# A change to a kernel

A Trainium2 kernel in raw Bass. Each change is traced through the code before it is run; then its result is given, and at the end why.

## The inputs

From the reference program:

~~~python
D_MODEL = 1024
BATCH = 1
SEQ = 1024
DEPTH = 1
DEC_BATCH = 8
DEC_SEQ = 1
PAST_LEN = 8192
PAGE_SIZE = 128
HGRN_HEADS = 4
HGRN_DK = 128
HGRN_DV = 128
HGRN_KEY_WIDTH = HGRN_HEADS * HGRN_DK
HGRN_VAL_WIDTH = HGRN_HEADS * HGRN_DV
CHUNK = 32
CONV_WIDTH = 512
CONV_K = 3
IN_WIDTH = 2 * HGRN_KEY_WIDTH + 2 * HGRN_VAL_WIDTH + 3 * CONV_WIDTH + 2 * D_MODEL
N_EXPERTS = 64
TOP_K = 8
N_GROUPS = 8
TOPK_GROUPS = 4
EXPERT_FF = 256
SHARED_FF = 256
ROUTED_SCALE = 2.5
MOE_BLOCK = 128
NORM_EPS = 1e-6
kernel_name = "hgrn2_shortconv_moe_adaln_decode_step"
_drawn_inputs = setup_inputs
def setup_inputs(seed: int = 0) -> dict:
    key = jax.random.key(seed)
    ks = jax.random.split(key, 32)
    nrm = lambda k, shape, scale: jax.random.normal(k, shape, jnp.float32) * scale
    D = D_MODEL
    return {
        "x_prompt": nrm(ks[0], (BATCH, SEQ, D), 1.0),
        "x_sample": nrm(ks[1], (DEC_BATCH, DEC_SEQ, D), 1.0),
        "state_hgrn": nrm(ks[2], (DEPTH, DEC_BATCH, HGRN_HEADS, HGRN_DK, HGRN_DV), 0.3),
        "state_conv": nrm(ks[3], (DEPTH, DEC_BATCH, CONV_K - 1, CONV_WIDTH), 1.0),
        "c_prompt": nrm(ks[4], (BATCH, D), 1.0),
        "c_sample": nrm(ks[5], (DEC_BATCH, D), 1.0),
        "w_ada": nrm(ks[6], (DEPTH, D, 6 * D), 0.5 * D ** -0.5),
        "b_ada": nrm(ks[7], (DEPTH, 6 * D), 0.02),
        "norm_mix_g": 1.0 + nrm(ks[8], (DEPTH, D), 0.02),
        "norm_ffn_g": 1.0 + nrm(ks[9], (DEPTH, D), 0.02),
        "w_in": nrm(ks[10], (DEPTH, D, IN_WIDTH), D ** -0.5),
        "lb_logits": nrm(ks[11], (DEPTH + 1, HGRN_KEY_WIDTH), 0.3),
        "hgrn_norm_g": 1.0 + nrm(ks[12], (DEPTH, HGRN_HEADS, HGRN_DV), 0.02),
        "conv_w": nrm(ks[13], (DEPTH, CONV_K, CONV_WIDTH), CONV_K ** -0.5),
        "conv_b": nrm(ks[14], (DEPTH, CONV_WIDTH), 0.02),
        "w_out_hgrn": nrm(ks[15], (DEPTH, HGRN_VAL_WIDTH, D), HGRN_VAL_WIDTH ** -0.5),
        "w_out_conv": nrm(ks[16], (DEPTH, CONV_WIDTH, D), CONV_WIDTH ** -0.5),
        "w_o": nrm(ks[17], (DEPTH, D, D), D ** -0.5),
        "w_router": nrm(ks[18], (DEPTH, D, N_EXPERTS), D ** -0.5),
        "router_bias": nrm(ks[19], (DEPTH, N_EXPERTS), 0.01),
        "w_exp_gate": nrm(ks[20], (DEPTH, N_EXPERTS, D, EXPERT_FF), D ** -0.5),
        "w_exp_up": nrm(ks[21], (DEPTH, N_EXPERTS, D, EXPERT_FF), D ** -0.5),
        "w_exp_down": nrm(ks[22], (DEPTH, N_EXPERTS, EXPERT_FF, D), EXPERT_FF ** -0.5),
        "w_sh_gate": nrm(ks[23], (DEPTH, D, SHARED_FF), D ** -0.5),
        "w_sh_up": nrm(ks[24], (DEPTH, D, SHARED_FF), D ** -0.5),
        "w_sh_down": nrm(ks[25], (DEPTH, SHARED_FF, D), SHARED_FF ** -0.5),
        "final_norm_g": 1.0 + nrm(ks[26], (D,), 0.02),
    }
def setup_inputs(seed=0):
    import zlib
    import numpy as np
    out = dict(_drawn_inputs(seed))
    spreads = {}
    factors = {'hgrn_norm_g': 6.661, 'conv_b': 5.257, 'final_norm_g': 2.766}
    for name, (base, spread) in spreads.items():
        noise = np.random.default_rng([zlib.crc32(name.encode()), seed]).standard_normal(out[name].shape)
        drawn = base * np.exp(spread * noise) if base else spread * noise
        out[name] = __import__('jax').numpy.asarray(drawn.astype(out[name].dtype))
    for name, factor in factors.items():
        out[name] = (out[name] * factor).astype(out[name].dtype)
    return out
~~~

## The kernel

This version passes the check below. Parts that the changes do not touch are left out, as marked.

~~~python
import math
from contextlib import ExitStack
import numpy as np
import concourse.bass as bass
from concourse import mybir
ALU = mybir.AluOpType
ACT = mybir.ActivationFunctionType
AX = mybir.AxisListType
F32 = mybir.dt.float32
F32R = mybir.dt.float32r
BF16 = mybir.dt.bfloat16
F16 = mybir.dt.float16
I32 = mybir.dt.int32
U32 = mybir.dt.uint32
P = 128
D = 1024
KD = D // P
T = 1024
NS = 8
TT = T + NS
TILES = T // P + 1
PIECE = TT // 3
PIECES = TT // PIECE
H = 4
HK = 128
W = 512
CH = W // P
CHUNK = 32
CPG = P // CHUNK
GROUPS = T // P
E = 64
EG = 8
FF = 256
TOPK, TOPG = 8, 4
SCALE = 2.5
EPS = 1e-6
ROW0 = 1
ROWS = ROW0 + TT
LAST_ROW = ROWS - 1
XW = D + E
ITEMS = 2 * E
GRP = E // EG
CROWS = 32
# ... lines 44 to 50 stand in the diff
WHOLE = 12582912.0
COLUMNS = (4, 5, 6, 3, 0, 1, 2)
def rows_of(t):
    return P if t < TILES - 1 else NS
class Steps:
    def __init__(self, eng, sem):
        self.eng, self.sem, self.n, self.shift = eng, sem, 0, 0
    def run(self, ins):
        ins.then_inc(self.sem, 1)
        self.n += 1
    def settle(self):
        self.eng.wait_ge(self.sem, self.shift + self.n)
    def link(self, ins):
        self.run(ins)
        self.settle()
    def enter(self, i, per):
        self.at, self.per = self.n, per
        self.shift = i * per
    def leave(self, times):
        assert self.n - self.at == self.per, (self.n - self.at, self.per)
        self.shift = 0
        self.n = self.at + self.per * times
def layer(nc, a, o):
    with ExitStack() as top:
        stages = [top.enter_context(ExitStack()), top.enter_context(ExitStack())]
        held, past = [], []
        def sem(name):
            held.append(stages[0].enter_context(nc.semaphore(name)))
            return held[-1]
        def next_stage():
            stages[1].close()
            stages.reverse()
            past[:] = held
            held.clear()
        def tidy(pool):
            for s in past:
                pool.sem_clear(s)
        def sb(name, shape, dt=F32, ctx=top, side=None):
            return ctx.enter_context(nc.sbuf_tensor(name, shape, dt, side=side))
        banks = [top.enter_context(nc.psum_tensor(f"bank{i}", [P, 512], F32)) for i in range(8)]
        mod_d = nc.dram_tensor("mod_d", [NS + 1, 6 * D], F32).ap()
        gates_d = nc.dram_tensor("gates_d", [2 * KD, P, TT], F32).ap()
        g_d = nc.dram_tensor("g_d", [CH, P, TT], F32).ap().rearrange("c p t -> p c t")
        b_d = nc.dram_tensor("b_d", [CH, P, TT], F32).ap().rearrange("c p t -> p c t")
        x2_d = nc.dram_tensor("x2_d", [TT, D], F32).ap()
        xe_d = nc.dram_tensor("xe_d", [ROWS, XW], F32).ap()
        acc_d = nc.dram_tensor("acc_d", [ROWS, D], F32).ap()
        ident = sb("ident", [P, P])
        eps = sb("eps", [P, 1])
        trunk = top.enter_context(ExitStack())
        at = -(-nc.sbuf_base // 32) * 32
        hT = sb("hT", [P, KD, TT], ctx=trunk)
        hT_hi = nc.alloc_sbuf_tensor_at("hT_hi", [P, KD, TT], F32R, offset=at)
        assert nc.sbuf_base == at + KD * TT * 4
        NPAR = KD + 2 * CH + H + 3 * CH + CH
        par = sb("par", [P, NPAR], ctx=trunk)
        cT = sb("cT", [P, KD, CROWS], ctx=trunk)
        x_p = a["x_prompt"].rearrange("b t d -> (b t) d")
        x_s = a["x_sample"].rearrange("b t d -> (b t) d")
        def x_rows(t):
            return x_p[t * P:(t + 1) * P, :] if t < TILES - 1 else x_s
        w_in = a["w_in"].rearrange("l (k p) n -> p (l k) n", p=P)
        split = top.enter_context(ExitStack())
        hT_lo = sb("hT_lo", [P, KD, TT], F32R, split, "right")
        w_raw = sb("w_raw", [P, KD, P], F32, split, "right")
        early = top.enter_context(ExitStack())
        w_hi = [sb("w_hi0", [P, 2, KD, P], F32R, early, "right")]
        w_lo = [sb("w_lo0", [P, 2, KD, P], F32R, early, "right")]
        ada_v = a["w_ada"].rearrange("l (k p) n -> p (l k) n", p=P)
        b_ada_v = a["b_ada"].rearrange("l (n j c) -> l j n c", j=4, c=P)
        mod_v = mod_d.rearrange("r (n j c) -> r j n c", j=4, c=P)
        def condition(pe, bank, w):
            for k in range(KD):
                for j in range(4):
                    last = pe.matmul(bank[j * CROWS:(j + 1) * CROWS, 0:P], cT[:, k, :], w[:, k, j * P:(j + 1) * P],
                                     start=(k == 0), stop=(k == KD - 1))
            return last
        with ExitStack() as c1:
            par_rows = sb("par_rows", [NPAR, P], ctx=c1)
            c_rows = sb("c_rows", [NS + 1, D], ctx=c1)
# ... lines 131 to 152 left out
            with nc.Block() as block:
# ... lines 154 to 275 left out
                def _(dve):
# ... lines 277 to 291 left out
                    dve.sem_inc(par_T, 1)
# ... lines 293 to 382 left out
        with ExitStack() as c5:
            def far(name, shape, dt=F32):
                return sb(name, shape, dt, c5, "right")
            wdn = far("wexp_down", [P, RING, FF // P, D])
            wexp = far("wexp", [P, RING, 2, KD * FF])
            table = far("table", [1, ITEMS + AHEAD, 3], I32)
            starts = far("starts", [1, E], I32)
            total = far("total", [1, 1], I32)
            lists = far("lists", [P, ITEMS + AHEAD], U32)
            ix = [far(f"ix{b}", [P, 1], U32) for b in range(RING)]
            xg = nc.alloc_sbuf_tensor_at("xg", [P, ROOMS, XW], F32, offset=at)
            next_stage()
            up_in = [top.enter_context(nc.semaphore(f"up_in{i}")) for i in range(RING)]
            down_in = top.enter_context(nc.semaphore("down_in"))
            gat = [top.enter_context(nc.semaphore(f"gat{b}")) for b in range(RING)]
            routing(nc, tidy, a, sb, sem, banks, ident, hT, xe_d, acc_d, table, starts, total, lists, ix, xg, gat, wexp, wdn,
# ... lines 399 to 401 left out
            experts(nc, tidy, a, sb, sem, banks, ident, xe_d, acc_d, table, starts, total, lists, ix, xg, gat, wexp, wdn, up_in,
                    down_in, o, eps, x2_d, mod_d)
def project_in(nc, tidy, a, ctx, sb, sem, banks, par, ident, w_in, hT_hi, hT_lo, qT, fT, gT, bT, vv, u_end, raw, w_hi, w_lo,
# ... lines 405 to 417 left out
    passed = sem("w_passed")
# ... lines 419 to 426 left out
    with nc.Block() as block:
# ... lines 428 to 443 left out
        def _(pool):
            tidy(pool)
            pool.sem_inc(hi_ok, 1)
# ... lines 447 to 449 left out
            with pool.Fori(1, PASSES) as i:
                for c in range(CH):
                    pool.wait_ge(raw_in, i * (16 * CH) + 16 * c)
                    pool.wait_ge(w_used, i * CH + c + 1)
                    pool.sem_inc(passed, 1)
                    pool.tensor_copy(w_hi[c // 2][:, c % 2], raw[:]).then_inc(hi_ok, 1)
        @block.tensor
        def _(pe):
            pe.sem_inc(w_used, CH)
# ... lines 459 to 497 left out
        def _(act):
            act.sem_inc(ps_read, NB)
# ... lines 500 to 525 left out
        def _(dve):
# ... lines 527 to 532 left out
            dve.sem_inc(lb_ok, 1)
# ... lines 534 to 558 left out
            dve.sem_inc(w_ready, 1)
# ... lines 560 to 575 left out
            for c in range(CH):
                short_conv(c)
                if c == CH - 1:
                    dve.sem_inc(yb_ok, 1)
# ... lines 580 to 587 left out
def token_mixers(nc, tidy, a, o, sb, sem, banks, par, ident, eps, w_in, gates_d, hT_hi, hT_lo, qT, fT, gT, bT, vv, u_end, raw, g_d,
                 b_d, spilled, O_HG, load_branch):
    GA = 7 * W
    with ExitStack() as ctx:
# ... lines 592 to 611 left out
        def round_gate(pool, tile, j):
            pool.wait_ge(wg_in, tile * 16)
            pool.wait_ge(gate_ps, (tile - 1) * PIECES)
            pool.sem_inc(rounding, 1)
# ... lines 616 to 623 left out
        def store_gate(pool, tile):
# ... lines 625 to 628 left out
            for n in range(PIECES):
                pool.wait_ge(gate_out[n], tile * 16 + 16)
                pool.sem_inc(gate_free, 1)
# ... lines 632 to 660 left out
        passed = sem("mk_passed")
# ... lines 662 to 681 left out
        with nc.Block() as block:
            @block.gpsimd
            def _(pool):
# ... lines 685 to 700 left out
                pool.sem_inc(gate_read, 1)
                pool.sem_inc(gate_free, PIECES)
# ... lines 703 to 745 left out
            def _(dve):
# ... lines 747 to 749 left out
                def prepare(g, b):
# ... lines 751 to 764 left out
                    dve.sem_inc(qk_ok, 1)
# ... lines 766 to 768 left out
                def finish(g, b, ahead):
                    dve.wait_ge(att_ps, g + 1)
                    dve.sem_inc(passed, 1)
# ... lines 772 to 775 left out
                    for j in range(CPG):
# ... lines 777 to 784 left out
                        if j >= CPG - 2:
                            dve.sem_inc(S_ok, 1)
# ... lines 787 to 793 left out
            def _(pe):
                for ahead_by_one in (am_ok, kR_ok, S_ok, o_ok, o_ps, turned_ok):
                    pe.sem_inc(ahead_by_one, 1)
# ... lines 797 to 1018 left out
def merge(nc, tidy, a, sb, sem, banks, gates_d, yaT, ybT, m_hi, m_lo, wo_raw, wo_in, condition, ada_v, b_ada_v, mod_v,
          wo, gate, w_ok, load, w01, w01_ok, mod_out):
    with ExitStack() as ctx:
# ... lines 1022 to 1032 left out
        with nc.Block() as block:
# ... lines 1034 to 1099 left out
            def _(dve):
                dve.sem_inc(free, 3)
                dve.sem_inc(mod_ok, 2)
# ... lines 1103 to 1110 left out
                def pair_of_tiles(i, amid=None):
                    for r in range(2 * PIECES):
# ... lines 1113 to 1123 left out
                        dve.sem_inc(free, 1)
# ... lines 1125 to 1288 left out
def routing(nc, tidy, a, sb, sem, banks, ident, hT, xe_d, acc_d, table, starts, total, lists, ix, xg, gat, wexp, wdn, up_in,
            down_in):
    with ExitStack() as ctx:
# ... lines 1292 to 1327 left out
        past = tile("past", [E, ITEMS + AHEAD], BF16)
        iota = tile("iota", [P, ITEMS + AHEAD])
# ... lines 1330 to 1344 left out
        ix_ok, hot_ok, worth_ok, ids_ps = (sem("s5" + n) for n in "ix ho wo id".split())
        pieces = [(f, n) for f in range(FF // P) for n in range(PIECES)]
        FULL = TILES - 1
        with nc.Block() as block:
# ... lines 1349 to 1375 left out
            def _(pool):
# ... lines 1377 to 1382 left out
                pool.iota(iota[:], [[1, ITEMS + AHEAD]], base=0, channel_multiplier=0,
# ... lines 1384 to 1405 left out
                for b in range(2):
                    pool.wait_ge(ix_ok, b + 1)
                    pool.indirect_dma_start(out=xg[:, b, 0:XW], out_offset=None, in_=xe_d,
                                            in_offset=bass.IndirectOffsetOnAxis(ap=ix[b][:, 0:1], axis=0),
                                            bounds_check=LAST_ROW, oob_is_err=False).then_inc(gat[b], 16)
            CONST = 11
            @block.tensor
            def _(pe):
# ... lines 1414 to 1455 left out
                n = ITEMS + AHEAD
# ... lines 1457 to 1523 left out
            def _(dve):
# ... lines 1525 to 1572 left out
                dve.sem_inc(wt_ok, 1)
# ... lines 1574 to 1579 left out
                dve.sem_inc(nb_ok, 1)
# ... lines 1581 to 1604 left out
                dve.tensor_scalar(past[:], iota[0:E, 0:ITEMS + AHEAD], nb[:, 2:3], None, ALU.is_ge).then_inc(past_ok, 1)
# ... lines 1606 to 1618 left out
                n = ITEMS + AHEAD
# ... lines 1620 to 1623 left out
                s.run(dve.tensor_copy(lists[:, ITEMS:], idle[:].to_broadcast([P, AHEAD])))
# ... lines 1625 to 1630 left out
                for b in range(RING):
                    dve.tensor_copy(ix[b][:], lists[:, b:b + 1]).then_inc(ix_ok, 1)
# ... lines 1633 to 1646 left out
def experts(nc, tidy, a, sb, sem, banks, ident, xe_d, acc_d, table, starts, total, lists, ix, xg, gat, wexp, wdn, up_in, down_in,
            o, eps, x2_d, mod_d):
    with ExitStack() as ctx:
# ... lines 1650 to 1666 left out
        wcol = tile("wcol", [P, RING])
# ... lines 1668 to 1670 left out
        (ix_ok, ixs_ok, x_tp, xhi_ok, xlo_ok, wc_ok, whi_ok, wlo_ok, gu_ps, sg_ok, h_ok, h_tp, h0hi_ok, h0lo_ok, h1_ok, dhi_ok,
         dlo_ok, d0_ps, dn_ps, ob_ok, up_ok, pad_ok) = (sem("s6" + n) for n in names)
        passed = sem("s6passed")
# ... lines 1674 to 1678 left out
        def blocks(eng, body):
            with eng.Fori(0, ITEMS // SPAN) as span:
                with eng.If(entry(eng, span * SPAN, 0, E) < E):
                    with eng.Fori(0, SPAN // RING) as part:
                        for q in range(RING):
                            i = span * SPAN + part * RING + q
# ... lines 1685 to 1689 left out
        def blocks_done(eng):
            return eng.value_load(total[0:1, 0:1], min_val=E, max_val=ITEMS)
        last = Final(nc, a, o, sem, banks, ident, eps, wexp, acc_d, kept_in, w_at)
        def down_first(e):
            return wdn[:, bass.ds(e & (RING - 1), 1), 0, :].rearrange("p a n -> p (a n)")
        def gathered(i, q, ahead):
            return (i - q) * 4 + 16 * ((q + ahead) // RING + 1)
        with nc.Block() as block:
            @block.sync
            def _(sp):
                def blocks_to(e):
                    return sp.value_load(starts[0:1, bass.ds(e, 1)], min_val=1, max_val=ITEMS)
                def landed_up(slot, round_):
                    sp.wait_ge(up_in[slot], 64 * round_ + 64)
                    sp.sem_inc(up_ok, 1)
                def next_up(part, g):
                    at, slot = part * EG + g, g % RING
                    sp.wait_ge(wlo_ok, blocks_to(at - 3) * 2)
                    load_up(sp, a, wexp, expert_at(part, g), slot, up_in[slot])
                def next_down(part, g):
                    at, slot = part * EG + g, g % RING
                    before = blocks_to(at - 3)
                    sp.wait_ge(down_in, 32 * at)
                    sp.wait_ge(dn_ps, before)
                    sp.wait_ge(dlo_ok, before)
                    load_down(sp, a, wdn, expert_at(part, g), slot, down_in)
                landed_up(0, 0)
                landed_up(1, 0)
                for e in range(2, RING):
                    load_up(sp, a, wexp, expert_at(0, e), e, up_in[e])
                    sp.wait_ge(down_in, 32 * e)
                    load_down(sp, a, wdn, expert_at(0, e), e, down_in)
                for e in range(2, RING):
                    landed_up(e, 0)
                for j in range(RING, EG):
                    next_up(0, j)
                    if j > RING:
                        landed_up(j - 1 - RING, 1)
                next_down(0, RING)
                with sp.Fori(1, GRP) as part:
                    for g in range(EG):
                        next_down(part - (0 if g >= 3 else 1), (g - 3) % EG)
                        next_up(part, g)
                        if g in (0, RING):
                            landed_up(RING - 1, part * 2 - 1 + g // RING)
                        else:
                            landed_up((g - 1) % RING, part * 2 + g // RING)
                landed_up(RING - 1, E // RING - 1)
                for g in range(EG - 3, EG):
                    next_down(GRP - 1, g)
                for slot in range(2):
                    sp.wait_ge(wlo_ok, blocks_to(E - 3 + slot) * 2)
                    for t in range(4 * slot, 4 * slot + 4):
                        sp.dma_start(kept_tile(wexp, t), x2_d[t * P:(t + 1) * P, :]).then_inc(kept_in, 16)
                sp.wait_ge(wlo_ok, blocks_to(E - 1) * 2)
                sp.dma_start(kept_tile(wexp, TILES - 1)[0:NS, :], x2_d[T:, :]).then_inc(kept_in, 16)
                sp.dma_start(kept_tile(wexp, TILES), mod_d[NS:NS + 1, 5 * D:].to_broadcast([P, D])).then_inc(kept_in, 16)
                sp.dma_start(kept_tile(wexp, TILES + 1)[0:NS, :], mod_d[0:NS, 5 * D:]).then_inc(kept_in, 16)
                sp.dma_start(kept_tile(wexp, TILES + 2), a["final_norm_g"].rearrange("(a n) -> a n", a=1).to_broadcast([P, D])
                             ).then_inc(kept_in, 16)
                sp.wait_ge(down_in, 32 * E)
                sp.wait_ge(kept_in, 16 * (TILES + 3))
                n = blocks_done(sp)
                sp.wait_ge(wlo_ok, n * 2 + 5)
                sp.sem_inc(ended, 1)
                sp.wait_ge(gu_ps, n + 1)
                sp.sem_inc(ended, 1)
                sp.wait_ge(dn_ps, n)
                sp.sem_inc(ended, 1)
                sp.wait_ge(added[0], ((n + 1) >> 1) * 16 + 16)
                sp.sem_inc(passed, 1)
                sp.wait_ge(added[1], (n >> 1) * 16 + 16)
                sp.sem_inc(ended, 1)
                last.sync(sp)
            @block.gpsimd
            def _(pool):
                pool.memset(none[:], 0.0).then_inc(pad_ok, 1)
                pool.wait_ge(pad_ok, 1)
                for c in range(2):
                    pool.dma_start(acc_d[0:ROW0, c * (D // 2):(c + 1) * (D // 2)].rearrange("t (j n) -> t j n", j=2),
                                   none[:].unsqueeze(1).to_broadcast([ROW0, 2, D // 4])).then_inc(added[c], 16)
                tidy(pool)
                def gather(j, q):
                    pool.indirect_dma_start(out=xg[:, q % ROOMS, 0:XW], out_offset=None, in_=xe_d,
                                            in_offset=bass.IndirectOffsetOnAxis(ap=ix[q][:, 0:1], axis=0),
                                            bounds_check=LAST_ROW, oob_is_err=False).then_inc(gat[q], 16)
# ... lines 1776 to 1787 stand in the diff
                    pool.wait_ge(ixs_ok, i + 1)
                    pool.wait_ge(added[1 - b], ((entry(pool, i, 2, ITEMS) + b) >> 1) * 16 + 16)
                    pool.sem_inc(passed, 1)
                    pool.indirect_dma_start(out=acc_d, out_offset=bass.IndirectOffsetOnAxis(ap=ixs[b][:, 0:1], axis=0),
                                            in_=ob[:, b, :], in_offset=None, bounds_check=LAST_ROW, oob_is_err=False,
                                            compute_op=ALU.add).then_inc(added[b], 16)
                blocks(pool, block_of)
                n = blocks_done(pool)
                pool.wait_ge(added[0], ((n + 1) >> 1) * 16 + 16)
                pool.sem_inc(passed, 1)
                pool.wait_ge(added[1], (n >> 1) * 16 + 16)
                for q in range(RING):
                    pool.wait_ge(gat[q], 16 * ((n + AHEAD + RING - 1 - q) // RING))
            @block.tensor
            def _(pe):
                def turn(j, q, here):
                    pe.wait_ge(gat[q], here)
                    if j is not 0:
                        pe.wait_ge(xlo_ok, 2 * j)
                    for k in range(KD):
                        last = pe.transpose(banks[1 + k // 4][:, (k % 4) * P:(k % 4 + 1) * P], xg[:, q % ROOMS, k * P:(k + 1) * P],
                                            ident[:])
                    last.then_inc(x_tp, 1)
                def up(j, b):
                    pe.wait_ge(xlo_ok, 2 * j + 2)
                    pe.wait_ge(wlo_ok, 2 * j + 2)
                    for k in range(KD):
                        for n, (stat, mov) in enumerate(((x_hi, w_hi), (x_hi, w_lo), (x_lo, w_hi))):
                            last = pe.matmul(banks[0][:].rearrange("p (g n) -> p g n", g=2), stat[:, b, k, :],
                                             mov[:, b, :, k * FF:(k + 1) * FF], start=(k == 0 and n == 0),
                                             stop=(k == KD - 1 and n == 2))
                    last.then_inc(gu_ps, 1)
                pe.sem_inc(ob_ok, 2)
                turn(0, 0, 16)
                turn(1, 1, 16)
                up(0, 0)
                def block_of(i, q):
                    b = q % 2
                    e = entry(pe, i, 1, E - 1)
                    pe.wait_ge(h_ok, i + 1)
                    for f in range(FF // P):
                        last = pe.transpose(banks[3][:, f * P:(f + 1) * P], hh[:].rearrange("p (n f) -> p f n", f=FF // P)[:, f, :], ident[:])
                    last.then_inc(h_tp, 1)
                    turn(i + 2, (q + 2) % RING, gathered(i, q, 2))
                    up(i + 1, 1 - b)
                    slot = e & (RING - 1)
                    pe.wait_ge(ob_ok, 2 * i + 2)
                    pe.wait_ge(h0lo_ok, i + 1)
                    pe.wait_ge(dlo_ok, i + 1)
                    for half in range(2):
                        for n, (stat, mov) in enumerate(((h0_hi, d0_hi), (h0_hi, d0_lo), (h0_lo, d0_hi))):
                            last = pe.matmul(banks[4 + half][:], stat[:], mov[:, half * 512:half * 512 + 512], start=(n == 0),
                                             stop=False)
                    last.then_inc(d0_ps, 1)
                    pe.wait_ge(h1_ok, i + 1)
                    pe.wait_ge(down_in, e * 32 + 32)
                    for half in range(2):
                        last = pe.matmul(banks[4 + half][:], h1[:],
                                         wdn[:, bass.ds(slot, 1), 1, half * 512:half * 512 + 512].rearrange("p a n -> p (a n)"),
# ... lines 1847 to 1852 stand in the diff
                pe.wait_ge(kept_in, 16 * (TILES + 3))
                last.tensor(pe)
            @block.scalar
            def _(act):
                def take(j, b):
                    act.wait_ge(x_tp, j + 1)
                    for half in range(2):
                        act.activation(x_hi[:, b, 4 * half:4 * half + 4, :].rearrange("p k n -> p (k n)"),
                                       banks[1 + half][:], ACT.Copy).then_inc(xhi_ok, 1)
                def round_weights(j, b, amid=None):
                    e = entry(act, j, 1, E - 1)
                    act.wait_ge(up_ok, e + 1)
                    for g in range(2):
                        if g and amid:
                            amid()
                        act.activation(w_hi[:, b, g, :],
                                       wexp[:, bass.ds(e & (RING - 1), 1), g, :].rearrange("p a n -> p (a n)"),
                                       ACT.Copy).then_inc(whi_ok, 1)
                def round_down(j):
                    e = entry(act, j, 1, E - 1)
                    act.wait_ge(down_in, e * 32 + 32)
                    if j is not 0:
                        act.wait_ge(d0_ps, j)
                    act.sem_inc(passed, 1)
                    act.activation(d0_hi[:], down_first(e), ACT.Copy).then_inc(dhi_ok, 1)
                def gate(j):
                    act.wait_ge(gu_ps, j + 1)
                    act.activation(sg[:], banks[0][:, 0:FF], ACT.Silu).then_inc(sg_ok, 1)
                take(0, 0)
                round_weights(0, 0)
                take(1, 1)
                round_weights(1, 1)
                round_down(0)
                gate(0)
                round_weights(2, 0)
                def block_of(i, q):
                    b = q % 2
                    act.wait_ge(h_tp, i + 1)
                    act.activation(h1[:], banks[3][:, P:FF], ACT.Copy).then_inc(h1_ok, 1)
                    act.activation(h0_hi[:], banks[3][:, 0:P], ACT.Copy).then_inc(h0hi_ok, 1)
                    take(i + 2, b)
                    gate(i + 1)
                    round_weights(i + 3, 1 - b, lambda: round_down(i + 1))
                    act.wait_ge(dn_ps, i + 1)
                    act.wait_ge(wc_ok, i + 1)
                    act.wait_ge(ixs_ok, i + 1)
                    for half in range(2):
                        act.activation(ob[:, b, 512 * half:512 * half + 512], banks[4 + half][:], ACT.Copy,
                                       scale=wcol[:, q:q + 1]).then_inc(ob_ok, 1)
                blocks(act, block_of)
                last.scalar(act)
            @block.vector
            def _(dve):
                def take(j, b):
                    for half in range(2):
                        at = slice(4 * half, 4 * half + 4)
                        dve.wait_ge(xhi_ok, 2 * j + half + 1)
                        dve.tensor_tensor(x_lo[:, b, at, :].rearrange("p k n -> p (k n)"), banks[1 + half][:],
                                          x_hi[:, b, at, :].rearrange("p k n -> p (k n)"), ALU.subtract).then_inc(xlo_ok, 1)
                def weight(e, q, here):
                    dve.wait_ge(gat[q], here)
                    dve.sem_inc(passed, 1)
                    dve.tensor_copy(wcol[:, q:q + 1], xg[:, q % ROOMS, bass.ds(e + D, 1)]).then_inc(wc_ok, 1)
                def rest_of_weights(e, j, b, g):
                    dve.wait_ge(whi_ok, 2 * j + g + 1)
                    dve.tensor_tensor(w_lo[:, b, g, :],
                                      wexp[:, bass.ds(e & (RING - 1), 1), g, :].rearrange("p a n -> p (a n)"),
                                      w_hi[:, b, g, :], ALU.subtract).then_inc(wlo_ok, 1)
                def rest_of_down(e, j):
                    dve.wait_ge(dhi_ok, j + 1)
                    dve.tensor_tensor(d0_lo[:], down_first(e), d0_hi[:], ALU.subtract).then_inc(dlo_ok, 1)
                def turned(j):
                    dve.wait_ge(h0hi_ok, j + 1)
                    dve.tensor_tensor(h0_lo[:], banks[3][:, 0:P], h0_hi[:], ALU.subtract).then_inc(h0lo_ok, 1)
                def gate(j):
                    dve.wait_ge(sg_ok, j + 1)
                    dve.tensor_tensor(hh[:], sg[:], banks[0][:, FF:], ALU.mult).then_inc(h_ok, 1)
                def to_gather(j, q):
                    dve.tensor_copy(ix[q][:], lists[:, bass.ds(j, 1)]).then_inc(ix_ok, 1)
                def to_add(j, b):
                    dve.tensor_copy(ixs[b][:], lists[:, bass.ds(j, 1)]).then_inc(ixs_ok, 1)
                e = entry(dve, 0, 1, E - 1)
                weight(e, 0, 16)
                take(0, 0)
                for g in range(2):
                    rest_of_weights(e, 0, 0, g)
# ... lines 1939 to 1944 stand in the diff
                gate(0)
                rest_of_weights(entry(dve, 2, 1, E - 1), 2, 0, 0)
                def block_of(i, q):
                    b = q % 2
                    to_gather(i + AHEAD, (q + AHEAD) % RING)
                    e = entry(dve, i + 2, 1, E - 1)
                    weight(e, (q + 2) % RING, gathered(i, q, 2))
                    rest_of_weights(e, i + 2, b, 1)
                    turned(i)
                    take(i + 2, b)
                    gate(i + 1)
                    dve.wait_ge(added[b], (i - b) * 8 + 16)
                    dve.sem_inc(passed, 1)
                    to_add(i, b)
                    rest_of_weights(entry(dve, i + 3, 1, E - 1), i + 3, 1 - b, 0)
                    rest_of_down(entry(dve, i + 1, 1, E - 1), i + 1)
# ... lines 1961 to 1966 stand in the diff
    BY_DVE = (4, TILES - 1)
    BY_PE = tuple(range(4)) + tuple(range(5, TILES - 1))
    LEAD = 3
    def __init__(self, nc, a, o, sem, banks, ident, eps, wexp, acc_d, kept_in, at):
        def tile(name, shape):
            nonlocal at
            where, at = at, at + -(-math.prod(shape[1:]) // 8) * 32
            return nc.alloc_sbuf_tensor_at(name, shape, F32, offset=where)
        self.banks, self.ident, self.eps, self.wexp, self.acc_d = banks, ident, eps, wexp, acc_d
        self.aa = tile("aa", [P, TILES, D])
        self.yy = tile("yy", [P, 4, D])
        self.sqj = tile("sqf", [P, D])
        self.ssq = tile("ssqf", [P, TILES, 2])
        self.bias = tile("biasf", [P, TILES])
        self.sd = tile("sdf", [P, TILES])
        self.inv = tile("invf", [P, TILES])
        self.g2, self.g2s, self.fg = (kept_tile(wexp, TILES + j) for j in range(3))
        (self.prod_ok, self.sum_ps, self.sum_ok, self.half_ok, self.bias_ok, self.sq_ok, self.sd_ok, self.inv_ok, self.y_ok) = (
            sem("s7" + n) for n in "prod sps sum half bias sq sd inv y".split())
        self.a_in = [sem(f"s7a{t}") for t in range(TILES)]
        self.out = [sem(f"s7o{j}") for j in range(4)]
        y_p = o["y_prompt"].rearrange("b t d -> (b t) d")
        y_s = o["y_sample"].rearrange("b t d -> (b t) d")
        self.y = [y_p[t * P:(t + 1) * P, :] if t < TILES - 1 else y_s for t in range(TILES)]
    def xx(self, t):
        return kept_tile(self.wexp, t)[0:rows_of(t), :]
    def sums(self, t, half):
        return self.banks[2 * (self.BY_PE.index(t) % 4) + half][0:rows_of(t), :]
    def sync(self, sp):
        for t in range(TILES):
            r = rows_of(t)
            sp.dma_start(self.aa[0:r, t, :], self.acc_d[ROW0 + t * P:ROW0 + t * P + r, :]).then_inc(self.a_in[t], 16)
        for t in range(TILES):
            sp.wait_ge(self.y_ok, t + 1)
            sp.dma_start(self.y[t], self.yy[0:rows_of(t), t % 4, :]).then_inc(self.out[t % 4], 16)
        for j in range(4):
            sp.wait_ge(self.out[j], 16 * ((TILES + 3 - j) // 4))
    def tensor(self, pe):
        def residual(t):
            for half in range(2):
                pe.matmul(self.sums(t, half), self.ident[:], self.xx(t)[:, half * 512:(half + 1) * 512], start=True, stop=False)
        def ffn(t):
            pe.wait_ge(self.prod_ok, t + 1)
            for half in range(2):
                last = pe.matmul(self.sums(t, half), self.ident[:], self.aa[:, t, half * 512:(half + 1) * 512],
                                 start=False, stop=True)
            last.then_inc(self.sum_ps, 1)
        for t in self.BY_PE[0:4]:
            residual(t)
        for q, t in enumerate(self.BY_PE):
            ffn(t)
            if q >= 1 and q + 3 < len(self.BY_PE):
                pe.wait_ge(self.y_ok, self.BY_PE[q - 1] + 1)
                residual(self.BY_PE[q + 3])
    def scalar(self, act):
        ssq, sqj, bias = self.ssq, self.sqj, self.bias
        for t in range(TILES):
            r = rows_of(t)
            if t in self.BY_DVE:
                act.wait_ge(self.sum_ok, self.BY_DVE.index(t) + 1)
                act.activation(sqj[0:r, :], self.aa[0:r, t, :], ACT.Square, accum_out=ssq[0:r, t, 1:2]).then_inc(self.sq_ok, 1)
                added = self.eps[0:r, 0:1]
            else:
                act.wait_ge(self.sum_ps, self.BY_PE.index(t) + 1)
                act.activation(sqj[0:r, 0:512], self.sums(t, 0), ACT.Square,
                               accum_out=ssq[0:r, t, 0:1]).then_inc(self.half_ok, 1)
                act.activation(sqj[0:r, 512:], self.sums(t, 1), ACT.Square, accum_out=ssq[0:r, t, 1:2]).then_inc(self.sq_ok, 1)
                act.wait_ge(self.half_ok, self.BY_PE.index(t) + 1)
                act.activation(bias[0:r, t:t + 1], ssq[0:r, t, 0:1], ACT.Identity, scale=1.0 / D,
                               bias=self.eps[0:r, 0:1]).then_inc(self.bias_ok, 1)
                act.wait_ge(self.bias_ok, self.BY_PE.index(t) + 1)
                added = bias[0:r, t:t + 1]
            act.wait_ge(self.sq_ok, t + 1)
            act.activation(self.sd[0:r, t:t + 1], ssq[0:r, t, 1:2], ACT.Sqrt, scale=1.0 / D, bias=added).then_inc(self.sd_ok, 1)
    def vector(self, dve):
        def total(t):
            r = rows_of(t)
            acc = self.aa[0:r, t, :]
            dve.wait_ge(self.a_in[t], 16)
            dve.tensor_tensor(acc, acc, (self.g2 if t < TILES - 1 else self.g2s)[0:r, :], ALU.mult).then_inc(self.prod_ok, 1)
# ... lines 2047 to 2091 left out
~~~

## The check

Each version is built for the chip and then run in the instruction-level simulator with its race detector on. The run must end, and the outputs must be finite and agree with the reference within bounds. A version can fail by a data race, a semaphore race, a deadlock, NaN or inf, wrong values, a read of memory that it has not written, or a refusal by the build. The simulator fills memory that was never written with NaN and refuses most reads of bytes that still belong to an earlier tile.

## Change 1, to the kernel above

~~~diff
--- before.py
+++ after.py
@@ -44,7 +44,7 @@
 NADA = 6 * D // 512
 FIRST = 4
 SPAN = 8
-AHEAD = 4
+AHEAD = 5
 ROOMS = 2
 RING = 4
 NEG = -1e30
@@ -1776,12 +1776,14 @@
                 for j in range(ROOMS, AHEAD):
                     pool.wait_ge(x_tp, j - 1)
                     pool.wait_ge(wc_ok, j - 1)
-                    gather(j, j)
+                    if j >= RING:
+                        pool.wait_ge(ix_ok, j - 3)
+                    gather(j, j % RING)
                 def block_of(i, q):
                     b = q % 2
-                    pool.wait_ge(x_tp, i + 3)
-                    pool.wait_ge(wc_ok, i + 3)
-                    pool.wait_ge(ix_ok, i + 1)
+                    pool.wait_ge(x_tp, i + 4)
+                    pool.wait_ge(wc_ok, i + 4)
+                    pool.wait_ge(ix_ok, i + 2)
                     pool.sem_inc(passed, 1)
                     gather(i + AHEAD, (q + AHEAD) % RING)
                     pool.wait_ge(ob_ok, 2 * i + 4)
@@ -1847,6 +1849,7 @@
                                          start=False, stop=True)
                     last.then_inc(dn_ps, 1)
                 blocks(pe, block_of)
+                pe.sem_inc(x_tp, 1)
                 n = blocks_done(pe)
                 pe.wait_ge(wlo_ok, n * 2 + 5)
                 pe.wait_ge(ob_ok, n * 2 + 2)
@@ -1939,6 +1942,7 @@
                 e = entry(dve, 1, 1, E - 1)
                 weight(e, 1, 16)
                 take(1, 1)
+                to_gather(4, 0)
                 for g in range(2):
                     rest_of_weights(e, 1, 1, g)
                 rest_of_down(entry(dve, 0, 1, E - 1), 0)
@@ -1961,6 +1965,11 @@
                 dve.wait_ge(added[0], 16)
                 dve.wait_ge(added[1], 16)
                 blocks(dve, block_of)
+                n = blocks_done(dve)
+                for q in range(RING):
+                    dve.wait_ge(gat[q], 16 * ((n + 3 + RING - 1 - q) // RING))
+                    dve.sem_inc(passed, 1)
+                dve.sem_inc(wc_ok, 1)
                 dve.wait_ge(kept_in, 16 * (TILES + 3))
                 last.vector(dve)
 class Final:
~~~

### Trace

1. The hunks, in order.
 - `AHEAD` 4 to 5: widths of `table`, `lists`, `past`, `iota`, the idle tail of `lists`, and the index `i + AHEAD`.
 - Pool prologue: one more gather, j=4, on `ix[0]`, room 0, `gat[0]`, after `ix_ok`. In the loop, thresholds of `x_tp`, `wc_ok` and `ix_ok` rise by one.
 - PE: `pe.sem_inc(x_tp, 1)` after its blocks.
 - DVE prologue: `to_gather(4, 0)`, which writes `ix[0]` and increments `ix_ok`.
 - DVE tail: `blocks_done`, four waits on `gat`, four `passed`, and one `wc_ok`.

2. Sizes. `table` grows from 132·12=1584 to 1596 bytes, `lists` and `iota` from 528 to 532, `past` from 264 to 266. Rounded to 32 bytes these are 1600, 544, 544 and 288 both before and after, so space is unchanged. The largest index `i + AHEAD` is 127+5=132, inside 133 columns. `lists[:, ITEMS:]` is five columns and its broadcast takes `AHEAD`. The routing matmuls that use `n = ITEMS + AHEAD` are left out; nothing printed shows how odd n=133 is used there.

3. Who writes `ix[0]` before gather 4? Routing fills `ix[0..3]` and issues gathers 0 and 1. DVE runs `weight(e, 0, 16)`, which waits on `gat[0]` at 16, then `to_gather(4, 0)`. Gather 0 has therefore finished with `ix[0]`. The Pool waits `ix_ok >= j - 3 = 1` before gather 4. Both sides close.

4. Index buffers in the loop. DVE block i writes `ix[(i+1)%4]`, last read by gather i+1.
 - Block 0 writes `ix[1]` after `weight(e, 1, 16)`.
 - Block 1 writes `ix[2]` after block 0 waited for gather 2.
 - Block 3 writes `ix[0]` after block 2 waited for gather 4.
 - Block 50 writes `ix[3]`; gather 51 was waited for in block 49.
 `ix_ok` is 1 after the prologue and i+2 after block i, exactly what the Pool waits for. No early overwrite exists.

5. Rooms. Gather j needs block j-2 transposed and its weight column copied. Gather 4 waits for `x_tp >= 3` and `wc_ok >= 3`, blocks 0 to 2. Gather i+5 shares its room with i+3; `x_tp >= i+4` and `wc_ok >= i+4` cover block i+3. At i=50, gather 55 goes to room 1 after block 53's 54th increment. Correct for every block that is really read.

6. Can the later Pool wait form a cycle? Pool block i now needs `turn(i+3)` in PE block i+1 and `weight(i+3)` in DVE block i+1, before scatter i is issued.
 - PE block i needs `ob_ok >= 2i+2`, the outputs of block i-1. PE block i+1 reaches its turn after `h_ok >= i+2`, from `gate(i+1)` in DVE block i.
 - DVE block i waits `added[b] >= (i-b)*8+16`, which is scatter i-2, already issued by Pool block i-2.
 - ACT block i needs `ixs_ok >= i+1` and `dn_ps >= i+1`, neither requiring scatter i.
 - `turn(i+3)` needs gather i+3, issued in Pool block i-2.
 At i=0, gather 4 needs PE and DVE block 0, which need gather 2, issued earlier. The initial `added` DMAs are issued earlier too. The SP's weight loads stand behind waits on `wlo_ok`, `dlo_ok`, `dn_ps`, `down_in` and `up_in`, and its waits on `added` come after them. No cycle.

7. Last trip, i=n-1. Pool wants `x_tp >= n+3`, `wc_ok >= n+3`, `ix_ok >= n+1`. PE gives 2+n+1=n+3, DVE gives 2+n+1=n+3, and `ix_ok` reaches 1+n. With n=64 these are 67, 67 and 65. The tail increments need no scatter n-1: DVE's last `to_add` needs scatter n-3, and its new `gat` waits cover only gathers through n+2, the last of which Pool block n-3 issued. The end does not hang.

8. Who orders gather n+4 after gather n+2, whose room nobody reads? DVE waits on `gat[q]` for n+3 gathers, 0 to n+2. For n=64, 67 gathers give 17, 17, 17, 16, so thresholds 272, 272, 272, 256. Gather 66 is the 17th on `gat[2]`, so 272 means it landed. Only then does `wc_ok` get its last increment and gather 68 go out. Write after write is ordered.

9. Could gather n+3, in flight, help meet those waits? For n=64 gather 67 is on `gat[3]`, whose threshold 256 was already reached by gather 63. Pool issued gather 67 after `wc_ok >= 66`, after DVE had waited for gather 63. The wait is met by the right increments. In the loop, gather i+5 shares `gat` with i+1, and both readers of i+1 precede `x_tp` and `wc_ok` at i+4. The final Pool waits count n+5 gathers, and 5+n were issued.

10. May the bare increments arrive early? `pe.sem_inc(x_tp, 1)` follows `turn(n+1)`, whose increment is n+2. ACT `take(n+1)` waits for n+2 and then reads banks 1 and 2; Pool gather n+3 waits for n+2 as well. The Trainium skill's PSUM page says that a sequencer increment may fire before dispatched matmuls complete. Between them PE waits for `xlo_ok >= 2n+2`, `wlo_ok >= 2n+2`, `ob_ok >= 2n`, `h0lo_ok >= n`, `dlo_ok >= n`, `h1_ok >= n` and `down_in`; `h0lo_ok` depends on `h_tp`, issued before `turn(n+1)`. None of these proves the transposes complete. By that page the substitution is formally possible.

11. How likely is it in execution? The eight transposes of `turn(n+1)` come before 24 matmuls of `up(n)`, a wait on `h0lo_ok`, six more matmuls, a wait on `h1_ok` and two down matmuls, all dispatched first. TensorE's queue is 64 deep, so depth alone does not force completion, although matmuls complete in program order. Whether the detector treats a bare increment as behind the same engine's earlier increments is not printed. Passing code has the similar `dve.sem_inc(S_ok, 1)` inside `finish`, but its surroundings are left out, so this stays open.

12. DVE's `wc_ok` increment has the same form: `weight(n+1)` gives n+2, the bare one n+3. Between them DVE executes `take(n+1)`, which waits on `xhi_ok` from ACT, and several further instructions. The copy is long finished in time, though no wait on `wc_ok` itself intervenes. ACT waits for at most n, unaffected.

13. Final phase. `Final` receives `w_at`; its value is left out. SP previously started its loads without waiting for gather n+3, so the new trailing gather n+4, also not waited for by SP, adds no kind of access beyond that one, in the same `xg` rooms. `blocks_done(dve)` reads `total`, written before this block and read the same way by PE, Pool and SP. `passed` is never waited on in the printed lines.

14. Weighing. Counts, rooms, index buffers and the last trip all agree. The riskiest new access is gather n+4 over gather n+2, closed by DVE's `gat` waits before `dve.sem_inc(wc_ok, 1)`. The residual risk is the bare `x_tp` increment standing in for the last transpose's, a semaphore race if it is judged strictly. The forecast is a pass, with that reservation.

Verdict before the run: it passes the check (chance of passing: 68 in 100).

### Result

The version failed with a semaphore race.

~~~text
SemaphoreRace: PE (I-8585) increments semaphore 104:s6tp from 94 to 95 and is not ordered after Pool (I-7814)'s wait for it >= 94, which can be met by PE (I-8506) (incremented it to 94) and also by this update: on hardware the wait may pass after either.
~~~

## Trying a fix

Step 10 found it: s6tp is `x_tp`. With n=92, `turn(93)` makes 94, Pool block 90 waits for 94, and the bare `pe.sem_inc(x_tp, 1)` makes 95. It must follow proof of 94. Step 12's `wc_ok` increment needs the same cure.

~~~diff
--- before.py
+++ after.py
@@ -1850,6 +1850,7 @@
                     last.then_inc(dn_ps, 1)
                 blocks(pe, block_of)
+                n = blocks_done(pe)
+                pe.wait_ge(x_tp, n + 2)
                 pe.sem_inc(x_tp, 1)
-                n = blocks_done(pe)
                 pe.wait_ge(wlo_ok, n * 2 + 5)
                 pe.wait_ge(ob_ok, n * 2 + 2)
@@ -1970,4 +1971,5 @@
                     dve.wait_ge(gat[q], 16 * ((n + 3 + RING - 1 - q) // RING))
                     dve.sem_inc(passed, 1)
+                dve.wait_ge(wc_ok, n + 2)
                 dve.sem_inc(wc_ok, 1)
                 dve.wait_ge(kept_in, 16 * (TILES + 3))
~~~

Each engine now waits until its own n+2 increments have landed, so the bare increment to n+3 is ordered after every increment that the waits for n+2 count. Two come from the prologue and n from the blocks, so neither wait can hang, and neither depends on the last scatter. The remaining risk lies in left-out code: the final phase around the trailing gather, or a fault that the race hid. Chance of passing: 85 in 100.

The patched version passed the check.

The pass confirms the change with its `x_tp` increment ordered; it was not run on a chip. The wait on `x_tp` is a cure, and keeps the fifth gather and all of the tail. "Step 12's `wc_ok` increment needs the same cure" is false: DVE's wait for `dhi_ok` in its last block already follows from that copy. Its new wait adds an order that held before, and no run tested that hunk alone.

## Why change 1 failed

A `>=` wait for a count is safe from an increment that comes after the wait, or after the increments that it counts. The skill's PSUM page gives the chip's side: a sequencer increment waits only for earlier instructions to be dispatched.

Before the change, `turn` was the only source of `x_tp` in these lines, and its increments come from TensorE instructions that complete in order. On a chip the early count could do harm (not run): the Pool's gather could overwrite rows that are still being transposed, and ACT's `take` could read banks 1 and 2 early.

The trace in hindsight. Step 10 found the exact fault and called the substitution "formally possible". Step 11 then weighed it by counting instructions "all dispatched first" and left it open, and step 14 forecast a pass with that reservation. Dispatch is what the cited page refuses as proof of completion. Asking which PE wait before the bare increment follows from `turn(n+1)` finds none.

Step 12 treated the `wc_ok` increment as equal and closed it with "long finished in time"; the try took up the likeness and added a wait. The case differs. DVE's `rest_of_down` for block n waits for `dhi_ok`, which needs `d0_ps >= n`, which needs `h0lo_ok >= n` from `turned(n-1)`. That DVE instruction is queued after `weight(n+1)`, and the skill gives VectorE a strict FIFO, so the copy was already proven complete. That order came from a chain of waits, and "in time" is no such reason.

To carry over. When a bare semaphore increment is added behind an engine's own completion increments, find, before it on that engine, an explicit drain behind the last of those instructions, a wait that follows from that last one, or a wait that follows from every wait which the bare count could help to meet. Intervening dispatched work is no proof, and without any such order the bare count can stand in for the real one.
